# A change to a kernel

A Trainium2 kernel in Tile for eight cores. Each change is traced through the code before it is run; then its result is given, and at the end why.

## The inputs

From the reference program:

~~~python
D_MODEL = 1024
BATCH = 1
SEQ = 1024
DEPTH = 1
HEAD_DIM = 64
DA_HEADS = 8
DA_V_DIM = 2 * HEAD_DIM
NSA_HEADS = 16
NSA_GROUPS = 2
NSA_HPG = NSA_HEADS // NSA_GROUPS
CMP_BLOCK = 32
CMP_STRIDE = 16
CMP_HIDDEN = 256
SLC_BLOCK = 64
SLC_TOPN = 16
WIN = 512
Q_BLOCK = 128
SLC_Q_BLOCK = 64
D_FF = 2816
ROPE_THETA = 10000.0
EPS = 1e-6
NEG_INF = -1e30
FORCE_SCORE = 1e9
DA_QK_W = DA_HEADS * 2 * HEAD_DIM
DA_V_W = DA_HEADS * DA_V_DIM
NSA_Q_W = NSA_HEADS * HEAD_DIM
NSA_KV_W = NSA_GROUPS * HEAD_DIM
NSA_GATE_W = 3 * NSA_HEADS
IN_WIDTHS = (DA_QK_W, DA_QK_W, DA_V_W, NSA_Q_W) + (NSA_KV_W,) * 6 + (NSA_GATE_W, D_MODEL, D_MODEL)
D_IN = sum(IN_WIDTHS)
kernel_name = 'hybrid_diffattn_nsa_macaron'
_drawn_inputs = setup_float32
def setup_float32(seed: int = 0) -> dict:
    key = jax.random.key(0)
    ks = jax.random.split(key, 24)
    f32 = jnp.float32
    def w(k, shape, fan_in):
        return jax.random.normal(k, shape, f32) * fan_in ** -0.5
    def gain(k, shape):
        return 1.0 + 0.05 * jax.random.normal(k, shape, f32)
    return {
        'x': jax.random.normal(ks[0], (BATCH, SEQ, D_MODEL), f32),
        'ffn1_norm': gain(ks[1], (DEPTH, D_MODEL)),
        'ffn1_w1': w(ks[2], (DEPTH, D_MODEL, D_FF), D_MODEL),
        'ffn1_w3': w(ks[3], (DEPTH, D_MODEL, D_FF), D_MODEL),
        'ffn1_w2': w(ks[4], (DEPTH, D_FF, D_MODEL), D_FF),
        'mix_norm': gain(ks[5], (DEPTH, D_MODEL)),
        'w_in': w(ks[6], (DEPTH, D_MODEL, D_IN), D_MODEL),
        'da_lambda': 0.1 * jax.random.normal(ks[7], (DEPTH, 4, HEAD_DIM), f32),
        'da_head_norm': gain(ks[8], (DEPTH, DA_HEADS, DA_V_DIM)),
        'cmp_pos': 0.1 * jax.random.normal(ks[9], (DEPTH, 2, CMP_BLOCK, HEAD_DIM), f32),
        'cmp_w1': w(ks[10], (DEPTH, 2, CMP_BLOCK * HEAD_DIM, CMP_HIDDEN), CMP_BLOCK * HEAD_DIM),
        'cmp_w2': w(ks[11], (DEPTH, 2, CMP_HIDDEN, HEAD_DIM), CMP_HIDDEN),
        'w_proj_da': w(ks[12], (DEPTH, DA_V_W, D_MODEL), DA_V_W),
        'w_proj_nsa': w(ks[13], (DEPTH, NSA_Q_W, D_MODEL), NSA_Q_W),
        'w_out': w(ks[14], (DEPTH, D_MODEL, D_MODEL), D_MODEL),
        'ffn2_norm': gain(ks[15], (DEPTH, D_MODEL)),
        'ffn2_w1': w(ks[16], (DEPTH, D_MODEL, D_FF), D_MODEL),
        'ffn2_w3': w(ks[17], (DEPTH, D_MODEL, D_FF), D_MODEL),
        'ffn2_w2': w(ks[18], (DEPTH, D_FF, D_MODEL), D_FF),
        'final_norm': gain(ks[19], (D_MODEL,)),
    }
def setup_float32(seed=0):
    import zlib
    import numpy as np
    out = dict(_drawn_inputs(seed))
    spreads = {}
    factors = {'da_head_norm': 3.021, 'cmp_pos': 3.813, 'ffn2_norm': 3.138}
    for name, (base, spread) in spreads.items():
        noise = np.random.default_rng([zlib.crc32(name.encode()), seed]).standard_normal(out[name].shape)
        drawn = base * np.exp(spread * noise) if base else spread * noise
        out[name] = __import__('jax').numpy.asarray(drawn.astype(out[name].dtype))
    for name, factor in factors.items():
        out[name] = (out[name] * factor).astype(out[name].dtype)
    return out
def setup_inputs():
    return {k: jnp.asarray(v).astype(jnp.bfloat16) for k, v in setup_float32(0).items()}
~~~

## The kernel

This version passes the check below. Parts that the changes do not touch are left out, as marked.

~~~python
import numpy as np
import ml_dtypes
from concourse import mybir
import concourse.bass as bass
from concourse import masks
from concourse.libnrt import PhysicalAddress, get_dma_mask_from_physical, logical_to_physical_core_id
from concourse.kernels.custom_comms.mesh import tile_mesh_alltoall_device, tile_mesh_allgather_device
AF = mybir.ActivationFunctionType
AX = mybir.AxisListType
OP = mybir.AluOpType
BF = mybir.dt.bfloat16
F32 = mybir.dt.float32
G = [list(range(8))]
EPS = 1e-6
LIMIT = int(np.float32(560.0).view(np.int32))
def input_shard_spec():
    return {
        "x": (None, ("core_a", "core_b"), None),
        "ffn1_w1": (None, None, "hbm"),
        "ffn1_w3": (None, None, "hbm"),
        "ffn1_w2": (None, "hbm", None),
        "ffn2_w1": (None, None, "hbm"),
        "ffn2_w3": (None, None, "hbm"),
        "ffn2_w2": (None, "hbm", None),
        "da_head_norm": (None, ("core_a", "core_b", "hbm"), None),
    }
def peer(arm, rank):
    lg = arm.logical - arm.logical % 8 + rank
    ph = logical_to_physical_core_id(lg % 128, arm.node_id_4 & 1, trn_type="TRN2")
    return ph, PhysicalAddress.from_phys(ph)
def rope_table():
    i = (np.arange(128) % 32).astype(np.float32)
    inv = (1.0 / (np.float32(10000.0) ** (i * 2.0 / 64.0))).astype(np.float32)
    ang = np.arange(1024, dtype=np.float32)[None, :] * inv[:, None]
    return np.stack([np.cos(ang), np.sin(ang)], axis=1).astype(ml_dtypes.bfloat16)
def kernel(tc, ins, outs):
    nc = tc.nc
    with tc.sbuf_pool(name="c", bufs=1) as cp, tc.sbuf_pool(name="w", bufs=15) as wp, \
            tc.sbuf_pool(name="t", bufs=2) as tp, tc.sbuf_pool(name="p", bufs=8) as ptp, \
            tc.psum_pool(name="big", bufs=2) as pbig, tc.psum_pool(name="o", bufs=2) as po, \
            tc.psum_pool(name="m", bufs=2) as pm:
        with tc.manual_schedule(engines={mybir.EngineType.PE, mybir.EngineType.Activation, mybir.EngineType.DVE}):
            body(tc, nc, ins, outs, cp, wp, tp, ptp, pbig, po, pm)
def body(tc, nc, ins, outs, cp, wp, tp, ptp, pbig, po, pm):
# ... lines 45 to 48 left out
    wz = cp.tile([128, 512], BF, name="wz")
    nc.vector.memset(wz[:], 0.0)
    warm = cp.tile([128, 2], F32, name="warm")
    nc.vector.memset(warm[:], 0.0)
    def keep_warm(n):
        ps = po.tile([128, 512], F32, name="o")
        for _ in range(n):
            nc.tensor.matmul(ps[:], lhsT=wz[:, 0:128], rhs=wz[:], start=True, stop=True)
    keep_warm(7)
    growr = cp.tile([128, 4096], BF, name="growr", tag="sdb")
    hgr = cp.tile([1, 128], BF, name="hgr")
    for i, nm in enumerate(("ffn1_norm", "mix_norm", "ffn2_norm")):
        nc.scalar.dma_start(out=growr[0:1, i * 1024:(i + 1) * 1024], in_=ins[nm][:, :])
    nc.scalar.dma_start(out=growr[0:1, 3072:4096], in_=ins["final_norm"][:].unsqueeze(0))
    nc.scalar.dma_start(out=hgr[:], in_=ins["da_head_norm"][0])
    xo = cp.tile([128, 1024], BF, name="xo", tag="xo")
    xt = cp.tile([128, 1024], BF, name="xt", tag="xt")
# ... lines 66 to 69 left out
    ident_t = cp.tile([128, 128], BF, name="ident")
    masks.make_identity(nc, ident_t[:])
    ident = ident_t[:]
    ones = cp.tile([1, 128], BF, name="ones")
    nc.gpsimd.memset(ones[:], 1.0)
    mhalf = cp.tile([128, 8], F32, name="mhalf")
    nc.gpsimd.memset(mhalf[:], -0.5)
    dmas = []
    def stream_dma(out, in_):
        d = nc.sync.dma_start(out=out, in_=in_)
        if len(dmas) >= 3:
            tc.add_manual_dep(d.ins, dmas[-3].ins.name, sdep, reason="keep the DMA queue short")
        dmas.append(d)
        return d
    gates_dma = {}
    def wload(shape, src):
        n = int(np.prod(shape))
        t = wp.tile([128, 2048], BF, name="w")
        v = t[:, 0:n]
        if len(shape) == 2:
            v = v.rearrange("p (a b) -> p a b", a=shape[0])
        stream_dma(v, src)
        return v
    def load_ffn(nm):
        w1 = ins[nm + "_w1"][0].rearrange("(n p) f -> p n f", p=128)
        w3 = ins[nm + "_w3"][0].rearrange("(n p) f -> p n f", p=128)
        w2 = ins[nm + "_w2"][0].rearrange("(n p) d -> p n d", p=128)
        l1 = []
        for c in range(0, 8, 2):
            a = wload([8, 256], w1[:, :, c * 128:(c + 2) * 128])
            b = wload([8, 256], w3[:, :, c * 128:(c + 2) * 128])
            for i in range(2):
                l1.append([[v[:, kd, i * 128:(i + 1) * 128] for kd in range(8)] for v in (a, b)])
        ab = []
        for w in (w1, w3):
            hv = [wload([4, 384], w[:, 4 * h:4 * h + 4, 1024:1408]) for h in range(2)]
            ab.append(hv)
        for i in range(3):
            l1.append([[hv[kd // 4][:, kd % 4, i * 128:(i + 1) * 128] for kd in range(8)] for hv in ab])
        l2 = []
        for c in range(0, 11, 2):
            m = min(2, 11 - c)
            a = wload([m, 1024], w2[:, c:c + m, :])
            for i in range(m):
                l2.append(a[:, i, :])
        return l1, l2
    grow = [cp.tile([128, 1024], BF, name=f"grow{i}") for i in range(4)]
    def gain_mm(i, n, out):
        nc.tensor.matmul(out, lhsT=ones[:], rhs=growr[0:1, i * 1024 + n * 512:i * 1024 + (n + 1) * 512], start=True, stop=True)
    for n in range(2):
        ps = pm.tile([128, 512], F32, name="m")
        gain_mm(0, n, ps[:])
        (nc.vector.tensor_copy if n else nc.scalar.copy)(grow[0][:, n * 512:(n + 1) * 512], ps[:])
    def v4(ap):
        return ap.rearrange("p (a b) -> p a b", a=4)
    class Norm:
        def __init__(self, g, w):
            self.g, self.w = g, w
            self.r = None
            self.ss = [tp.tile([128, 1], F32, name=f"ss{w}{n}") for n in range(1024 // w)]
            self.xg = [tp.tile([128, w], BF, name=f"xg{w}{n}", tag=f"xg{w}{n}", bufs=1 if w == 256 else 2) for n in range(1024 // w)]
        def square(self, n, src, dve=False):
            junk = tp.tile([128, 512], BF, name=f"junk{int(dve)}", bufs=1)[:, 0:self.w]
            if dve:
                nc.vector.scalar_tensor_tensor(out=junk, in0=src, scalar=1.0, in1=src, op0=OP.mult, op1=OP.mult, accum_out=self.ss[n][:])
            else:
                nc.scalar.activation(junk, src, AF.Square, accum_out=self.ss[n][:])
        def scale(self, n, src):
            nc.vector.tensor_tensor(self.xg[n][:], src, self.g[:, n * self.w:(n + 1) * self.w], op=OP.mult)
        def sumsq(self):
            for n in range(0, 1024 // self.w, 2):
                r = tp.tile([128, 1], F32, name="rs")
                nc.vector.tensor_scalar(r[:], self.ss[n][:], self.ss[n + 1][:], 1024 * EPS, op0=OP.add, op1=OP.add) if n == 0 else \
                    nc.vector.scalar_tensor_tensor(out=r[:], in0=self.ss[n][:], scalar=self.ss[n + 1][:], in1=self.r[:], op0=OP.add, op1=OP.add)
                self.r = r
            return self.r
        def prep(self):
            self.sumsq()
            nc.gpsimd.tensor_tensor(self.r[:], self.r[:], mhalf[:, 0:1], op=OP.pow)
        def finish(self, dst):
            if self.r is None:
                self.prep()
            r = self.r
            dg = tp.tile([128, 128], BF, name="dg")
            self.dg = nc.vector.tensor_scalar(dg[:], ident, r[:], 32.0, op0=OP.mult, op1=OP.mult)
            for n in range(2):
                ps = pm.tile([128, 512], F32, name="m")
                for c in range(4):
                    nc.tensor.matmul(ps[:, c * 128:(c + 1) * 128], lhsT=self.xg[(4 * n + c) * 128 // self.w][:, (4 * n + c) * 128 % self.w:(4 * n + c) * 128 % self.w + 128], rhs=dg[:], start=True, stop=True)
                if n == 0:
                    self.last = nc.scalar.copy(dst[n][:], v4(ps[:]))
                else:
                    nc.vector.tensor_copy(dst[n][:], v4(ps[:]))
    def hpair(nm, **kw):
        return [cp.tile([128, 4, 128], BF, name=f"{nm}{n}", **({"tag": f"{kw['tag']}{n}"} if kw else {})) for n in range(2)]
    def join(own, oth):
        h = [cp.tile([128, 4, 256], BF, name=f"hj{n}", tag=f"hj{n}") for n in range(2)]
        for n in range(2):
            nc.vector.tensor_copy(h[n][:, :, 0:128], own[n][:])
        for n in range(2):
            nc.vector.tensor_copy(h[n][:, :, 128:256], oth[n][:])
        return h
    def pair_send(rxs, srcs, stream):
        with tc.collective(replica_groups=G, shared_outs=[a[:] for a in rxs], sems=1, stream=stream) as cc:
            for arm in tc.SwitchCoreId([mybir.EngineType.Pool], n=256):
                ph, pa = peer(arm, (arm.logical % 8) ^ 1)
                for rx, src in zip(rxs, srcs):
                    cc.remote_dma(rx[:], src[:], remote_sem=cc.sems[0], pid=pa.pnc, routing_id=pa.rid,
                                  dma_engine_mask=get_dma_mask_from_physical(arm.pa.phys, ph))
            cc.wait_inc(cc.sems[0], 16 * len(rxs), acquire=[a[:] for a in rxs])
    def quarter_ps(q):
        return (po if q < 2 else pm).tile([128, 512], F32, name="o" if q < 2 else "m")
    def ffn(hown, hoth, W, xin, xs, stream, consume, mid=None, ahead=2):
        l1, l2 = W
        gs = [ptp.tile([128, 2, 512], BF, name="pt") for _ in range(6)]
        g = [gs[f // 2][:, f % 2, 0:256] for f in range(11)]
        early = []
        for f in range(ahead):
            if f < 2:
                ps = pm.tile([128, 512], F32, name="m")[:]
            elif f % 2 == 0:
                wide = pbig.tile([128, 1024], F32, name="big")
                ps = wide[:, 0:512]
            else:
                ps = wide[:, 512:1024]
            early.append(ps)
            for w in range(2):
                for kd in range(8):
                    nc.tensor.matmul(ps[:, w * 256:w * 256 + 128], lhsT=l1[f][w][kd], rhs=hown[kd // 4][:, kd % 4, :], start=(kd == 0), stop=(kd == 7))
        hT = join(hown, hoth)
        for f in range(11):
            if f < ahead:
                ps = early[f]
                for w in range(2):
                    for kd in range(8):
                        nc.tensor.matmul(ps[:, w * 256 + 128:w * 256 + 256], lhsT=l1[f][w][kd], rhs=hoth[kd // 4][:, kd % 4, :], start=(kd == 0), stop=(kd == 7))
            else:
                ps = pm.tile([128, 512], F32, name="m")[:]
                for w in range(2):
                    for kd in range(8):
                        nc.tensor.matmul(ps[:, w * 256:w * 256 + 256], lhsT=l1[f][w][kd], rhs=hT[kd // 4][:, kd % 4, :], start=(kd == 0), stop=(kd == 7))
            s = tp.tile([128, 256], BF, name="sil")
            self_last[0] = nc.scalar.activation(s[:], ps[:, 0:256], AF.Silu)
            nc.vector.tensor_tensor(g[f], s[:], ps[:, 256:512], op=OP.mult)
        if mid is not None:
            mid()
        part = [cp.tile([128, 512], BF, name=f"part{n}", tag=f"part{n}") for n in range(2)]
        recv = [cp.tile([128, 512], BF, name=f"recv{stream}{n}") for n in range(2)]
        for n in range(2):
            ps = pbig.tile([128, 1024], F32, name="big")
            for f in range(11):
                nc.tensor.matmul(ps[:, 0:512], lhsT=g[f][:, 128:256], rhs=l2[f][:, n * 512:(n + 1) * 512], start=(f == 0), stop=(f == 10))
            (nc.vector.tensor_copy if n == 0 else nc.scalar.copy)(part[n][:], ps[:, 0:512])
        pair_send(recv, part, stream)
        for q in range(4):
            nc.vector.scalar_tensor_tensor(out=xs[q][:], in0=recv[q // 2][:, (q % 2) * 256:(q % 2 + 1) * 256], scalar=0.5, in1=xin[q], op0=OP.mult, op1=OP.add)
        for q in range(4):
            ps = quarter_ps(q)
            for f in range(11):
                nc.tensor.matmul(ps[:, 0:256], lhsT=g[f][:, 0:128], rhs=l2[f][:, q * 256:(q + 1) * 256], start=(f == 0), stop=(f == 10))
            nc.vector.scalar_tensor_tensor(out=xs[q][:], in0=ps[:, 0:256], scalar=0.5, in1=xs[q][:], op0=OP.mult, op1=OP.add)
            consume(q)
    self_last = [None, None]
    keep_warm(7)
    W1 = load_ffn("ffn1")
    hpr = [hpair("ho", tag="ho"), hpair("ht", tag="ht")]
    nms = [Norm(grow[0], 512) for _ in range(2)]
    for i, xx in enumerate((xo, xt)):
        for n in range(2):
            nms[i].square(n, xx[:, n * 512:(n + 1) * 512], dve=(n == 1))
        for n in range(2):
            nms[i].scale(n, xx[:, n * 512:(n + 1) * 512])
        nms[i].prep()
    for i in range(2):
        nms[i].finish(hpr[i])
    def gain_row(i, after):
        for n in range(2):
            ps = po.tile([128, 512], F32, name="o")
            gain_mm(i, n, ps[:])
            ev = nc.scalar.copy(grow[i][:, n * 512:(n + 1) * 512], ps[:])
            tc.add_manual_dep(ev.ins, after.ins.name, ndep, reason="off the critical path")
    gain_row(1, nms[1].last)
    mats = cp.tile([128, 2560], BF, name="mats", tag="mats")
    def mat(i):
        return mats[:, i * 128:(i + 1) * 128]
    m0 = nc.gpsimd.memset(mats[:, 128:1280], 0.0)
    tc.add_manual_dep(m0.ins, nms[1].dg.ins.name, sdep, reason="GpSimd free for the first norms")
    id3 = ident.rearrange("p (c d) -> p c d", c=2)
    m3 = [mat(i).rearrange("p (c d) -> p c d", c=2) for i in range(10)]
    nc.gpsimd.tensor_scalar(m3[1][:, :, 0:32], id3[:, :, 32:64], -1.0, None, op0=OP.mult)
    nc.gpsimd.tensor_copy(m3[1][:, :, 32:64], id3[:, :, 0:32])
    for g in range(2):
        for e in range(2):
# ... lines 263 to 265 left out
            nc.gpsimd.tensor_copy(m3[6 + 2 * g + e][:, e, :], id3[:, g, :])
    tri, far, cmask = mat(10), mat(11), mats[:, 1536:2560]
    m1 = nc.gpsimd.memset(mats[:, 1280:2560], 1.0)
    tc.add_manual_dep(m1.ins, nms[1].dg.ins.name, sdep, reason="GpSimd free for the first norms")
    nc.gpsimd.affine_select(out=tri, in_=tri, pattern=[[1, 128]], compare_op=OP.is_ge, fill=0.0, base=0, channel_multiplier=-1)
# ... lines 271 to 274 left out
    cs = cp.tile([128, 2, 128], BF, name="cs")
    nc.scalar.dma_start(out=cs[:], in_=cs_d[:, :, bass.ds(pid * 128, 128)])
    pos = cp.tile([32, 128], BF, name="pos")
    nc.scalar.dma_start(out=pos[:], in_=ins["cmp_pos"][0].rearrange("s (i r) d -> (s i) (r d)", r=2))
    cw2 = cp.tile([128, 2, 2, 128], BF, name="cw2")
# ... lines 280 to 283 left out
    lamb = cp.tile([128, 4, 64], BF, name="lamb")
    nc.scalar.dma_start(out=lamb[:], in_=ins["da_lambda"][0].unsqueeze(0).to_broadcast([128, 4, 64]))
    xs = [cp.tile([128, 256], F32, name=f"x1{n}") for n in range(4)]
    nmx = Norm(grow[1], 256)
    def mix_half(n):
        nmx.square(n, xs[n][:])
        nmx.scale(n, xs[n][:])
    ffn(hpr[0], hpr[1], W1, [xo[:, q * 256:(q + 1) * 256] for q in range(4)], xs, "s0", mix_half)
    hT = hpair("hm")
    hgp = pm.tile([128, 512], F32, name="m")
    nc.tensor.matmul(hgp[:, 0:1], lhsT=hgr[:], rhs=ones[0:1, 0:1], start=True, stop=True)
    hg = cp.tile([128, 1], F32, name="hg")
    nc.vector.tensor_scalar(hg[:], hgp[:, 0:1], 0.8 * 128 ** 0.5, None, op0=OP.mult)
    keep_warm(10)
    nmx.finish(hT)
    lt = cp.tile([128, 2, 64], F32, name="lt")
    l4 = lamb[:].rearrange("p (a b) d -> p a b d", b=2)
    nc.vector.tensor_tensor(lt[:], l4[:, :, 0, :], l4[:, :, 1, :], op=OP.mult)
    lsum = cp.tile([128, 2], F32, name="lsum")
    nc.vector.reduce_sum(lsum[:], lt[:], axis=AX.X)
    lexp = cp.tile([128, 2], F32, name="lexp")
    ex = nc.scalar.activation(lexp[:], lsum[:], AF.Exp)
    tc.add_manual_dep(ex.ins, nmx.last.ins.name, ndep, reason="table switch off the critical path")
    nlam = cp.tile([128, 1], F32, name="nlam")
    nc.vector.tensor_tensor(nlam[:], lexp[:, 1:2], lexp[:, 0:1], op=OP.subtract)
    nc.vector.tensor_scalar(nlam[:], nlam[:], -0.2, None, op0=OP.add)
    w_in = ins["w_in"][0].rearrange("(n p) f -> p n f", p=128)
    def load_cols(c0, c1):
        return [(c, min(256, c1 - c), wload([8, min(256, c1 - c)], w_in[:, :, c:c + min(256, c1 - c)])) for c in range(c0, c1, 256)]
# ... lines 313 to 317 left out
    sda = cp.tile([128, 4096], BF, name="sda", tag="sda")[:][:, 0:2048].rearrange("p (a b) -> p a b", a=8)
    rxa = cp.tile([128, 8, 256], BF, name="rxa")
    sdb = cp.tile([128, 8, 512], BF, name="sdb", tag="sdb")
    rxb = cp.tile([128, 8, 512], BF, name="rxb")
    sd2 = cp.tile([128, 8, 400], BF, name="sd2")
    rx2 = cp.tile([128, 8, 400], BF, name="rx2")
# ... lines 324 to 328 left out
    def colw(W, c, n):
        for c0, m, v in W:
            if c0 <= c and c + n <= c0 + m:
                return v[:, :, c - c0:c - c0 + n]
        raise AssertionError
    def projT(W, cols):
        ps = pm.tile([128, 512], F32, name="m")
        for i, c in enumerate(cols):
            w = colw(W, c, 128)
            for kd in range(8):
                nc.tensor.matmul(ps[:, i * 128:(i + 1) * 128], lhsT=w[:, kd, :], rhs=hT[kd // 4][:, kd % 4, :], start=(kd == 0), stop=(kd == 7))
        return ps
    ps = projT(Wsm, (4096, 4224, 4352, 4608))
    sm = tp.tile([128, 4, 128], BF, name="smr", bufs=1)
    nc.scalar.copy(sm[:], v4(ps[:]))
    ps = pm.tile([128, 512], F32, name="m")
# ... lines 345 to 354 left out
    ps = pm.tile([128, 512], F32, name="m")
# ... lines 356 to 365 left out
    rot = po.tile([128, 512], F32, name="o")
    nc.tensor.matmul(rot[:, 0:256], lhsT=mat(1), rhs=sm[:, 2:4, :], start=True, stop=True)
    Cb2, Sb2 = (cs[:, i, :].unsqueeze(1).to_broadcast([128, 2, 128]) for i in range(2))
    kt = [tp.tile([128, 2, 128], BF, name=f"kt{i}", tag=f"t{i + 1}") for i in range(2)]
    nc.vector.tensor_tensor(kt[0][:], sm[:, 2:4, :], Cb2, op=OP.mult)
    nc.vector.tensor_tensor(kt[1][:], rot[:, 0:256].rearrange("p (a b) -> p a b", a=2), Sb2, op=OP.mult)
    nc.vector.tensor_tensor(kt[0][:], kt[0][:], kt[1][:], op=OP.add)
    pvs = [pbig.tile([128, 1024], F32, name="big") for _ in range(2)]
    for n in range(4):
# ... lines 375 to 377 left out
    kk = po.tile([128, 512], F32, name="o")
    for g in range(2):
        nc.tensor.matmul(kk[:, g * 256:(g + 1) * 256], lhsT=mat(2 + g), rhs=kt[0][:], start=True, stop=True)
    nc.scalar.copy(sd2[:, 0:4, 0:128], v4(pvs[0][:, 0:512]))
    for i in range(2):
        for g in range(2):
            o = g * 256 + i * 128
            nc.scalar.copy(sdb[:, 4 * g:4 * g + 4, 256 + 128 * i:384 + 128 * i], kk[:, o:o + 128].unsqueeze(1).to_broadcast([128, 4, 128]))
    nc.scalar.copy(sd2[:, 4:8, 0:128], v4(pvs[1][:, 0:512]))
    tile_mesh_alltoall_device(tc, rx2[:], sd2[:], replica_groups=G, stream="a2")
    ready = []
    jobs = [(W, base, sd, off, b) for (W, base, sd, off) in ((Wqda, 0, sda, 0), (Wkda, 1024, sda, 128), (Wqns, 3072, sdb, 0)) for b in range(2)]
    def rope_in(job):
        W, base, sd, off, b = job
        ps = projT(W, [base + (4 * b + i) * 128 for i in range(4)])
        if base == 3072:
            raw = sdb[:, 4 * b:4 * b + 4, 128:256]
        else:
            rawt = tp.tile([128, 512], BF, name="raw", tag="raw")
            raw = v4(rawt[:])
        nc.scalar.copy(raw, v4(ps[:]))
        return raw
    def rope_out(job, raw):
        W, base, sd, off, b = job
        t1 = tp.tile([128, 512], BF, name="t1", tag="t1")
        t2 = tp.tile([128, 512], BF, name="t2", tag="t2")
        rot = po.tile([128, 512], F32, name="o")
        nc.tensor.matmul(rot[:, 0:512], lhsT=mat(1), rhs=raw, start=True, stop=True)
        nc.vector.tensor_tensor(v4(t1[:]), raw, Cb, op=OP.mult)
        nc.vector.tensor_tensor(v4(t2[:]), v4(rot[:, 0:512]), Sb, op=OP.mult)
        self_last[1] = nc.vector.tensor_tensor(sd[:, 4 * b:4 * b + 4, off:off + 128], v4(t1[:]), v4(t2[:]), op=OP.add)
        ready.append(self_last[1])
        if base == 1024 and b == 1:
            tile_mesh_alltoall_device(tc, rxa[:], sda, replica_groups=G, stream="a1")
    posT = cp.tile([128, 32], BF, name="posT")
    ug = cp.tile([128, 4, 64], F32, name="ug")
    nc.gpsimd.memset(ug[:], 0.0)
    gel = cp.tile([128, 4, 2, 64], BF, name="gel")
    kcBD = cp.tile([128, 128], BF, name="kcBD")
    kcs = [[cp.tile([128, 512], BF, name=f"kcs{s}", tag=f"part{s}"), tp.tile([128, 512], BF, name=f"kcu{s}", tag=f"t{s + 1}")] for s in range(2)]
    u2 = cp.tile([128, 4, 64], F32, name="u2")
    cpt = [cp.tile([128, 512], BF, name=f"cpt{n}") for n in range(2)]
    vcBD = cp.tile([128, 2, 65], BF, name="vcBD")
    gt = cp.tile([128, 8, 6], F32, name="gt")
# ... lines 422 to 425 left out
    def cmp_pos_t():
        pps = pm.tile([128, 1024], BF, name="m")
        nc.tensor.transpose(pps[:, 0:32], pos[:], ident[0:32, 0:32])
        nc.vector.tensor_copy(posT[:], pps[:, 0:32])
    def cmp_in():
        nc.scalar.activation(gt[:], rx2[:, :, 390:396], AF.Tanh, scale=0.5)
        nc.vector.tensor_scalar(gt[:], gt[:], 0.5, 0.5, op0=OP.mult, op1=OP.add)
        for s in range(2):
            for a in range(2):
                p = posT[:, s * 16 + 8 * a:s * 16 + 8 * a + 8].unsqueeze(1).unsqueeze(1).to_broadcast([128, 8, 8, 8])
                nc.vector.tensor_tensor(kcs[s][a][:].rearrange("p (a b i) -> p a b i", a=8, b=8),
                                        rx2[:, :, 262 + 64 * s:326 + 64 * s].rearrange("p a (b i) -> p a b i", b=8), p, op=OP.add)
    cmp_pos_t()
    raws = []
# ... lines 440 to 448 left out
    rope_out(jobs[5], raws[5])
    tile_mesh_alltoall_device(tc, rxb[:], sdb[:], replica_groups=G, stream="a4")
    cw1 = ins["cmp_w1"][0].rearrange("s (i p) h -> s p i h", p=128)
    n0 = len(dmas)
    Wc1 = [[wload([8, 256], cw1[s][:, 8 * a:8 * a + 8, :]) for a in range(2)] for s in range(2)]
    tc.add_manual_dep(dmas[n0 + 3].ins, ready[3].ins.name, sdep, reason="exchange first")
    Wga = load_cols(4912, 5936)
    Wgb = load_cols(5936, 6960)
    def load_rows(nm):
        src = ins[nm][0].rearrange("(n p) d -> p n d", p=128)
        r = []
        for c in range(0, 8, 2):
            a = wload([2, 1024], src[:, c:c + 2, :])
            r += [a[:, 0, :], a[:, 1, :]]
        return r
    Wpda = load_rows("w_proj_da")
    Wpns = load_rows("w_proj_nsa")
    Wout = load_rows("w_out")
    stream_dma(grow[2][:], ins["ffn2_norm"][:, :].to_broadcast([128, 1024]))
    stream_dma(grow[3][:], ins["final_norm"][:].unsqueeze(0).to_broadcast([128, 1024]))
    W2 = load_ffn("ffn2")
    hid = []
    def cmp_hidden(s):
        if s == 0:
            hid.append(pm.tile([128, 512], F32, name="m"))
        hp = hid[0]
        for c in range(2):
            for i in range(16):
                nc.tensor.matmul(hp[:, (2 * s + c) * 64:(2 * s + c) * 64 + 63], lhsT=Wc1[s][i // 8][:, i % 8, c * 128:(c + 1) * 128],
                                 rhs=kcs[s][i // 8][:, i:i + 8 * 62 + 1:8], start=(i == 0), stop=(i == 15))
    def cmp_poly():
        nc.vector.tensor_copy(ug[:, :, 0:63], hid[0][:, 0:256].rearrange("p (a b) -> p a b", a=4)[:, :, 0:63])
        nc.vector.scalar_tensor_tensor(out=u2[:], in0=ug[:], scalar=0.044715, in1=ug[:], op0=OP.mult, op1=OP.mult)
        nc.vector.scalar_tensor_tensor(out=u2[:], in0=u2[:], scalar=1.0, in1=ug[:], op0=OP.add, op1=OP.mult)
    def cmp_gelu():
        nc.scalar.activation(u2[:], u2[:], AF.Tanh, scale=0.7978845608028654)
        for e in range(2):
            nc.vector.scalar_tensor_tensor(out=gel[:, :, e, :], in0=u2[:], scalar=1.0, in1=ug[:], op0=OP.add, op1=OP.mult)
    def cmp_kv():
        kb = pm.tile([128, 512], F32, name="m")
        for c in range(2):
            nc.tensor.matmul(kb[:, 0:64], lhsT=cw2[:, 0, c, :], rhs=gel[:, c, 0, :], start=(c == 0), stop=(c == 1))
        for c in range(2):
            nc.tensor.matmul(kb[:, 64:128], lhsT=gel[:, 2 + c, :, :].rearrange("p e n -> p (e n)"), rhs=cw2[:, 1, c, 0:64], start=(c == 0), stop=(c == 1))
        return lambda: cmp_kv_out(kb)
    def cmp_kv_out(kb):
        for e in range(2):
            sl = slice(64 * e, 64 * e + 64)
            nc.vector.tensor_scalar(kcBD[sl, sl], kb[sl, 0:64], 0.5, None, op0=OP.mult)
            nc.vector.tensor_scalar(vcBD[sl, e, 0:64], kb[sl, 64:128], 0.5, None, op0=OP.mult)
    def cmp_scores(hf):
        ps = pm.tile([128, 512], F32, name="m")
        for s in range(4):
            nc.tensor.matmul(ps[:, s * 128:(s + 1) * 128], lhsT=kcBD[:], rhs=rxb[:, 4 * hf + s, 128:256], start=True, stop=True)
        sl = slice(hf * 512, (hf + 1) * 512)
        nc.scalar.activation(cpt[hf][:], ps[:], AF.Exp, scale=0.125)
        return lambda: nc.vector.tensor_tensor(cpt[hf][:], cpt[hf][:], cmask[:, sl], op=OP.mult)
    sy = [cp.tile([128, 8, 128], BF, name=f"sy{w}") for w in range(2)]
    ry = [cp.tile([128, 8, 128], BF, name=f"ry{w}") for w in range(2)]
    def blocks(qb, window):
        T = 2 * qb
        lst = []
        for a in range(0, T, 2):
            if window and a < T - 4:
                continue
            if window and a == T - 4:
                lst.append(([(a + 1, 0, 256, 0), (a, 0, 128, 256)], "far"))
            else:
                lst.append(([(a, 0, 256, 0), (a + 1, 0, 256, 256)], None))
        lst.append(([(T, 0, 256, 0), (T + 1, 128, 128, 256)], "diag"))
        return lst
    class Group:
# ... lines 521 to 536 left out
        def start(self):
            self.O = [po.tile([128, 512], F32, name="o") for _ in range(2)]
        def cmp(self):
            if self.kind == "ns":
                for i in range(2):
                    t = 2 * self.qb + i
                    mm = nc.tensor.matmul(self.O[i][:, 0:130], lhsT=cpt[t // 4][:, (t % 4) * 128:(t % 4 + 1) * 128],
                                          rhs=vcBD[:].rearrange("p a b -> p (a b)"), start=False, stop=False)
                    tc.add_manual_dep(mm.ins, self.first[i].ins.name, ndep, reason="bank start first")
                    self.lasts.setdefault(i, []).append(mm)
        def scores(self, u):
            (rx, qo, ko, _, _, _, _), pairs, mk, _, _ = u
            ps = pbig.tile([128, 2, 512], F32, name="big")
# ... lines 550 to 558 left out
            pt = ptp.tile([128, 2, 512], BF, name="pt")
            nc.scalar.activation(pt[:, :, 0:wd], ps[:, :, 0:wd], AF.Exp, scale=0.125)
            return pt
        def mask(self, u, pt):
            mk = u[2]
            if mk == "diag":
                v = pt[:].rearrange("p e (a b) -> p e a b", a=2)[:, :, :, 0:128]
                nc.vector.tensor_tensor(v, v, tri.unsqueeze(1).unsqueeze(1).to_broadcast([128, 2, 2, 128]), op=OP.mult)
            elif mk == "far":
                v = pt[:, :, 128:384].rearrange("p e (a b) -> p e a b", a=2)
                nc.vector.tensor_tensor(v, v, far.unsqueeze(1).unsqueeze(1).to_broadcast([128, 2, 2, 128]), op=OP.mult)
        def av(self, u, pt):
            (_, _, _, vo, vn, oc, _), pairs, mk, left, fin = u
            todo = sorted(((q0 + d) // 128, kc_, col + d) for (kc_, q0, n, col) in pairs for d in range(0, n, 128))
            for i, kc_, col in todo:
                left[i] -= 1
                for e in range(2):
# ... lines 576 to 581 left out
                    elif key not in self.first:
                        tc.add_manual_dep(mm.ins, f.ins.name, ndep, reason="bank start first")
                    self.first[key] = mm
                    if left[i] == 0:
                        for l in self.lasts.get(i, []):
                            tc.add_manual_dep(mm.ins, l.ins.name, ndep, reason="bank stop last")
                        self.lasts.setdefault(i, []).append(mm)
        def finish(self):
            if self.kind == "da":
                ts = []
                for i in range(2):
                    Ov = self.O[i][:, 0:258].rearrange("p (e c) -> p e c", e=2)
                    rl = tp.tile([128, 2], F32, name="rl")
                    nc.vector.reciprocal(rl[:], Ov[:, :, 128])
                    t = tp.tile([128, 2, 128], F32, name="dat")
                    nc.vector.tensor_tensor(t[:], Ov[:, :, 0:128], rl[:].unsqueeze(2).to_broadcast([128, 2, 128]), op=OP.mult)
                    ts.append(t)
                def combine():
                    for i in range(2):
                        ov = oda[:, 2 * self.qb + i, :]
                        nc.vector.scalar_tensor_tensor(out=ov, in0=ts[i][:, 1, :], scalar=nlam[:], in1=ts[i][:, 0, :], op0=OP.mult, op1=OP.add)
                    da_square([2 * self.qb, 2 * self.qb + 1])
                return combine
            ts, rls = [], []
            Ovs = [self.O[i][:, 0:390].rearrange("p (x c) -> p x c", x=6) for i in range(2)]
            for i in range(2):
                rl = tp.tile([128, 6], F32, name="nrl")
                if self.qb == 0 and i == 0:
                    nc.vector.tensor_scalar(rl[:], Ovs[i][:, :, 64], 1e-30, None, op0=OP.max)
                    nc.vector.reciprocal(rl[:], rl[:])
                else:
                    nc.vector.reciprocal(rl[:], Ovs[i][:, :, 64])
                rls.append(rl)
            for i in range(2):
                rl = rls[i]
                nc.vector.tensor_tensor(rl[:].rearrange("p (b h) -> p b h", b=3), rl[:].rearrange("p (b h) -> p b h", b=3),
                                        gt[:, 2 * self.qb + i, :].rearrange("p (h b) -> p b h", b=3), op=OP.mult)
                t = tp.tile([128, 6, 64], BF, name="nst", bufs=4)
                nc.vector.tensor_tensor(t[:], Ovs[i][:, :, 0:64], rl[:].unsqueeze(2).to_broadcast([128, 6, 64]), op=OP.mult)
                ts.append(t)
            return ts
        def out_t(self, ts):
            tr = pm.tile([128, 512], F32, name="m")
            for i in range(2):
                tv = ts[i][:].rearrange("p (b h) d -> p b (h d)", b=3)
                for b in range(3):
                    nc.tensor.matmul(tr[:, i * 128:(i + 1) * 128], lhsT=tv[:, b, :], rhs=ident, start=(b == 0), stop=(b == 2))
            return lambda: nc.vector.tensor_copy(sy[1][:, 2 * self.qb:2 * self.qb + 2, :], tr[:, 0:256].rearrange("p (a b) -> p a b", a=2))
    gab = cp.tile([128, 2, 1024], BF, name="gab", tag="gab")
    def merge_gate(gi, n):
        w = (Wga, Wgb)[gi][n][2]
        ps = pm.tile([128, 512], F32, name="m")
        for kd in range(8):
            nc.tensor.matmul(ps[:, 0:256], lhsT=hT[kd // 4][:, kd % 4, :], rhs=w[:, kd, :], start=(kd == 0), stop=(kd == 7))
        return lambda: nc.scalar.activation(gab[:, gi, n * 256:(n + 1) * 256], ps[:, 0:256], AF.Tanh, scale=0.5)
    sdo = cp.tile([128, 2048], F32, name="oda", tag="sda")
    oda = sdo[:, 0:1024].rearrange("p (a b) -> p a b", a=8)
    dss = tp.tile([128, 8], F32, name="dss", bufs=1)
    da = {}
    def da_square(tiles):
        for i in tiles:
            junk = tp.tile([128, 8, 128], BF, name="dsq", bufs=1)[:, 0, :]
            nc.vector.scalar_tensor_tensor(out=junk, in0=oda[:, i, :], scalar=1.0, in1=oda[:, i, :], op0=OP.mult, op1=OP.mult, accum_out=dss[:, i:i + 1])
    def da_norm(yda):
        nc.vector.tensor_scalar(dss[:], dss[:], 128 * EPS, None, op0=OP.add)
        nc.gpsimd.tensor_tensor(dss[:], dss[:], mhalf[:], op=OP.pow)
        nc.gpsimd.tensor_tensor(yda[:], oda, dss[:].unsqueeze(2).to_broadcast([128, 8, 128]), op=OP.mult)
    def da_out(yda, tr):
        for i in range(8):
            nc.tensor.transpose(tr[:, i * 128:(i + 1) * 128], yda[:, i, :], ident)
        nc.vector.tensor_scalar(sy[0][:], tr[:].rearrange("p (a b) -> p a b", a=8), hg[:], None, op0=OP.mult)
    def da_norm_a():
        da["y"] = tp.tile([128, 8, 128], BF, name="day", bufs=1)
        da_norm(da["y"])
    def da_out_a():
        da_out(da["y"], pm.tile([128, 1024], BF, name="m"))
    ind = cp.tile([128, 2], BF, name="ind")
# ... lines 659 to 661 left out
    indf = cp.tile([128, 2], F32, name="indf")
    nc.gpsimd.tensor_copy(indf[:], ind[:])
    fl = cp.tile([128, 8], F32, name="fl")
    flb = [cp.tile([128, 1], BF, name=f"flb{w}") for w in range(2)]
    flr = [cp.tile([1, 1], F32, name=f"flr{w}") for w in range(2)]
# ... lines 667 to 669 left out
    def norm_sq(k):
        squares[k] = []
        for h in range(2 if k < 5 else 1):
            q = tp.tile([128, 512], BF, name="nsq", tag="raw")
            if k < 5:
                rx, o = norm_src[k]
                v = rx[:, 4 * h:4 * h + 4, o:o + 128]
                (nc.gpsimd if k < 4 else nc.vector).tensor_tensor(v4(q[:]), v, v, op=OP.mult)
            else:
                nc.vector.tensor_tensor(q[:, 0:128], kcBD[:], kcBD[:], op=OP.mult)
            squares[k].append(q)
    def norm_max(k):
        ps = pm.tile([128, 512], F32, name="m")
        n = 8 if k < 5 else 1
        for s in range(n):
            nc.tensor.matmul(ps[:, 2 * s:2 * s + 2], lhsT=squares[k][s // 4][:, (s % 4) * 128:(s % 4 + 1) * 128], rhs=ind[:], start=True, stop=True)
        return lambda: nc.vector.reduce_max(fl[:, k:k + 1], ps[:, 0:2 * n], axis=AX.X)
    def norm_red(w):
        nc.vector.reduce_max(flb[w][:], fl[:, 0:2] if w == 0 else fl[:, 2:6], axis=AX.X)
    def norm_all(w):
        tr = pm.tile([128, 1024], BF, name="m")
        nc.tensor.transpose(tr[0:1, 0:128], flb[w][:], ident)
        return lambda: nc.vector.reduce_max(flr[w][:], tr[0:1, 0:128], axis=AX.X)
    def norm_flag(w):
        flag.append(nc.values_load(flr[w][:].bitcast(mybir.dt.int32), skip_runtime_bounds_check_because="only compared with the limit"))
    def exact(w):
        fb = cp.tile([128, 2048], F32, name="fb", tag="sdb")
        S = fb[:, 0:1024]
# ... lines 698 to 700 left out
        ps = pbig.tile([128, 1024], F32, name="big")
        O = po.tile([128, 512], F32, name="o")
        tr = pm.tile([128, 1024], BF, name="m")
        mx = tp.tile([128, 2], F32, name="fmx")
        r = tp.tile([128, 2], F32, name="fr")
        P = tp.tile([128, 8, 128], BF, name="fP", tag="dsq", bufs=1)
        Pf = P[:].rearrange("p a b -> p (a b)")
        pt = tp.tile([128, 8, 128], BF, name="day", bufs=1)
        y = tp.tile([128, 2, 128], F32, name="dat")
        yb = tp.tile([128, 128], BF, name="ns1")
        def strip(v, n, step, base):
            nc.gpsimd.memset(v, 0.0)
            nc.gpsimd.affine_select(out=v, in_=v, pattern=[[-step, n]], compare_op=OP.is_ge, fill=-1e30, base=base, channel_multiplier=1)
# ... lines 714 to 718 left out
        def soft(rx, qo, ko, e, t, vo, vn, mask):
            nc.vector.tensor_scalar(yb[:].unsqueeze(1), rx[:, bass.ds(t, 1), qo:qo + 128], indf[:, e:e + 1], None, op0=OP.mult)
            for h in range(2):
                nc.tensor.matmul(ps[:, h * 512:(h + 1) * 512], lhsT=yb[:], rhs=rx[:, 4 * h:4 * h + 4, ko:ko + 128], start=True, stop=True)
            nc.vector.tensor_tensor(S, ps[:], mask[:, bass.ds(896 - 128 * t, 1024)], op=OP.add)
            nc.vector.reduce_max(mx[:, 0:1], S, axis=AX.X)
            nc.vector.tensor_scalar(mx[:, 0:1], mx[:, 0:1], -0.125, None, op0=OP.mult)
            nc.scalar.activation(Pf, S, AF.Exp, scale=0.125, bias=mx[:, 0:1])
            for j in range(8):
                nc.tensor.transpose(tr[:, j * 128:(j + 1) * 128], P[:, j, :], ident)
            nc.vector.tensor_copy(pt[:].rearrange("p a b -> p (a b)"), tr[:])
            for j in range(8):
                nc.tensor.matmul(O[:, 0:vn], lhsT=pt[:, j, :], rhs=rx2[:, j, vo:vo + vn], start=(j == 0), stop=(j == 7))
            nc.vector.reciprocal(r[:, 0:1], O[:, vn - 1:vn])
        with tc.For_i(0, 8) as t:
            if w == 0:
# ... lines 735 to 738 left out
                nc.vector.tensor_scalar(r[:, 0:1], r[:, 0:1], nlam[:], None, op0=OP.mult)
                nc.vector.scalar_tensor_tensor(out=ov, in0=O[:, 0:128].unsqueeze(1), scalar=r[:, 0:1], in1=ov, op0=OP.mult, op1=OP.add)
            else:
                g = gt[:, bass.ds(t, 1), :].rearrange("p a (h b) -> p (a b) h", b=3)
                nc.vector.tensor_copy(yb[:].unsqueeze(1), rxb[:, bass.ds(t, 1), 128:256])
                nc.tensor.matmul(ps[:, 0:128], lhsT=yb[:], rhs=kcBD[:], start=True, stop=True)
                S2 = S[:, 0:128].rearrange("p (e n) -> p e n", e=2)
                nc.vector.tensor_tensor(S2, ps[:, 0:128].rearrange("p (e n) -> p e n", e=2),
                                        cmpm[:, bass.ds(56 - 8 * t, 64)].unsqueeze(1).to_broadcast([128, 2, 64]), op=OP.add)
                nc.vector.reduce_max(mx[:], S2, axis=AX.X)
                nc.vector.tensor_scalar(r[:], mx[:], -1e29, None, op0=OP.is_gt)
                nc.vector.tensor_tensor(r[:], r[:], g[:, 0, :], op=OP.mult)
                nc.vector.tensor_scalar(mx[:], mx[:], -0.125, None, op0=OP.mult)
                for e in range(2):
                    nc.scalar.activation(P[:, 0, 64 * e:64 * e + 64], S2[:, e, :], AF.Exp, scale=0.125, bias=mx[:, e:e + 1])
                nc.tensor.transpose(tr[:, 0:128], P[:, 0, :], ident)
                nc.vector.tensor_copy(pt[:, 0, :], tr[:, 0:128])
                nc.tensor.matmul(O[:, 0:130], lhsT=pt[:, 0, :], rhs=vcBD[:].rearrange("p a b -> p (a b)"), start=True, stop=True)
                nc.vector.reciprocal(mx[:], O[:, 0:130].rearrange("p (e c) -> p e c", e=2)[:, :, 64])
                nc.vector.tensor_tensor(r[:], r[:], mx[:], op=OP.mult)
                for e in range(2):
                    nc.vector.tensor_scalar(y[:, 0, 64 * e:64 * e + 64], O[:, 65 * e:65 * e + 64], r[:, e:e + 1], None, op0=OP.mult)
                for e in range(2):
                    for b, (ko, vo, mask) in ((1, (256, 130, causal)), (2, (384, 196, window))):
                        soft(rxb, 0, ko, e, t, vo, 65, mask)
                        nc.vector.tensor_tensor(r[:, 0:1], r[:, 0:1], g[:, b, e:e + 1], op=OP.mult)
                        yv = y[:, 0, 64 * e:64 * e + 64]
                        nc.vector.scalar_tensor_tensor(out=yv, in0=O[:, 0:64], scalar=r[:, 0:1], in1=yv, op0=OP.mult, op1=OP.add)
                nc.vector.tensor_copy(yb[:], y[:, 0, :])
                nc.tensor.transpose(tr[:, 0:128], yb[:], ident)
                nc.vector.tensor_copy(sy[1][:, bass.ds(t, 1), :], tr[:, 0:128].unsqueeze(1))
        if w == 0:
# ... lines 771 to 775 left out
    for kind, order in (("da", (3, 0, 2, 1)), ("ns", (2, 0, 3, 1))):
        for qb in order:
            gr = Group(kind, qb)
            for j, u in enumerate(gr.units):
                flat.append((gr, u, j == 0, j == len(gr.units) - 1))
    gates = [lambda gi=gi, n=n: merge_gate(gi, n) for gi in range(2) for n in range(4)]
    def hid1():
        cmp_hidden(1)
        return cmp_poly
    at = {3: [lambda: cmp_hidden(0)], 4: [hid1], 6: [cmp_gelu], 8: [cmp_kv], 11: [lambda: cmp_scores(1)], 12: [lambda: cmp_scores(0)]}
    for k, u in enumerate((9, 11, 13, 15, 17, 20, 22, 24)):
        at.setdefault(u, []).append(gates[k])
    for k, (u0, u1) in enumerate(((3, 6), (6, 9), (11, 15), (15, 18), (19, 21), (21, 22))):
        at.setdefault(u1, []).append(lambda k=k: norm_max(k))
        at.setdefault(u0, []).append(lambda k=k: norm_sq(k))
# ... lines 791 to 795 left out
    def send(w):
        with tc.If(flag[w] > LIMIT, preferred_fallthrough_block=False):
            exact(w)
        tile_mesh_alltoall_device(tc, ry[w][:], sy[w][:], replica_groups=G, stream=f"a3{w}")
    pda = []
    def proj(w, n, ps):
        for c in range(8):
            nc.tensor.matmul(ps, lhsT=ry[w][:, c, :], rhs=(Wpda, Wpns)[w][c][:, n * 512:(n + 1) * 512], start=(c == 0), stop=(c == 7))
# ... lines 804 to 806 left out
    LA = 2
    n_u = len(flat)
    for i in range(-LA, n_u):
# ... lines 810 to 821 left out
        if i >= 0:
# ... lines 823 to 825 left out
            if isl:
                y = gr.finish()
                if gr.kind == "ns":
                    if i == n_u - 1:
                        pda.append(pbig.tile([128, 1024], F32, name="big"))
                        proj(0, 0, pda[0][:, 0:512])
                        gr.out_t(y)()
                    else:
                        later.setdefault(i + 2, []).append(lambda gr=gr, y=y: gr.out_t(y))
                else:
                    post.append(y)
                if gr.kind == "da" and flat[i + 1][0].kind == "ns":
# ... lines 838 to 852 left out
    for n in range(2):
        md = tp.tile([128, 512], BF, name="md0", tag="t1")
        nc.vector.scalar_tensor_tensor(out=md[:], in0=gab[:, 0, n * 512:(n + 1) * 512], scalar=1.0, in1=pda[0][:, n * 512:(n + 1) * 512], op0=OP.add, op1=OP.mult)
        das.append(md)
    keep_warm(4)
    mgs = []
    for n in range(2):
        sl = slice(n * 512, (n + 1) * 512)
        ps = pbig.tile([128, 1024], F32, name="big")
        proj(1, n, ps[:, 0:512])
        md = tp.tile([128, 512], BF, name="md1", tag="t2")
        nc.vector.scalar_tensor_tensor(out=md[:], in0=gab[:, 1, sl], scalar=1.0, in1=ps[:, 0:512], op0=OP.add, op1=OP.mult)
        mg = tp.tile([128, 512], BF, name="mg", tag="raw")
        nc.vector.tensor_tensor(mg[:], das[n][:], md[:], op=OP.add)
        mgs.append(mg)
    mt = []
    for n in range(2):
        tr = pm.tile([128, 1024], BF, name="m")
        for c in range(4):
            nc.tensor.transpose(tr[:, c * 128:(c + 1) * 128], mgs[n][:, c * 128:(c + 1) * 128], ident)
        mT = tp.tile([128, 4, 128], BF, name="mT")
        nc.scalar.copy(mT[:], v4(tr[:, 0:512]))
        mt.append(mT)
        if n == 0:
            keep_warm(4)
    nc.scalar.activation(warm[:], mt[1][:, 3, 0:2], AF.Silu)
    nm2 = Norm(grow[2], 256)
    for q in range(4):
        sl = slice(q * 256, (q + 1) * 256)
        ps = quarter_ps(q)
        for c in range(8):
            nc.tensor.matmul(ps[:, 0:256], lhsT=mt[c // 4][:, c % 4, :], rhs=Wout[c][:, sl], start=(c == 0), stop=(c == 7))
        nc.vector.scalar_tensor_tensor(out=xs[q][:], in0=ps[:, 0:256], scalar=0.5, in1=xs[q][:], op0=OP.mult, op1=OP.add)
        nm2.square(q, xs[q][:])
        nm2.scale(q, xs[q][:])
    h2 = hpair("h2", tag="ho")
    h2r = hpair("h2r")
    keep_warm(10)
    nm2.finish(h2)
    pair_send(h2r, h2, "s1")
    allr = [cp.tile(sh, BF, name=f"allr{q}", tag=t) for q, (sh, t) in enumerate((([128, 8, 512], "sdb"), ([128, 8, 512], "sda"), ([128, 8, 256], "gab"), ([128, 8, 320], "mats")))]
    allr = [t[:].rearrange("p a b -> p (a b)")[:, 0:2048].rearrange("p (a b) -> p a b", a=8) for t in allr]
    rs8 = cp.tile([128, 8, 1], F32, name="rs8")
    nmf = Norm(grow[3], 256)
    def fin(n):
        nmf.scale(n, xs[n][:])
        tile_mesh_allgather_device(tc, allr[n], nmf.xg[n][:], "R p f -> S p R f", replica_groups=G, stream=f"g{n}")
        nmf.square(n, xs[n][:])
    def mid():
        w = nc.scalar.activation(warm[:], mhalf[:, 0:2], AF.Abs_reciprocal_sqrt)
        tc.add_manual_dep(w.ins, self_last[0].ins.name, ndep, reason="table switch after the last silu")
    ffn(h2, h2r, W2, [t[:] for t in xs], xs, "s2", fin, mid, 4)
    r = nmf.sumsq()
    rr = tp.tile([128, 1], F32, name="r32")
    nc.scalar.activation(rr[:], r[:], AF.Abs_reciprocal_sqrt, scale=1.0 / 1024)
    tile_mesh_allgather_device(tc, rs8[:], rr[:], "R p f -> S p R f", replica_groups=G, stream="g2")
    dst = outs[0][0].rearrange("(r p) d -> p r d", p=128)
    for c in range(8):
        o = ptp.tile([128, 1024], BF, name="pt")
        for q in range(4):
            if c >= 6:
                nc.scalar.mul(o[:, q * 256:(q + 1) * 256], allr[q][:, c, :], rs8[:, c, :])
            else:
                nc.vector.tensor_scalar(o[:, q * 256:(q + 1) * 256], allr[q][:, c, :], rs8[:, c, :], None, op0=OP.mult)
        nc.sync.dma_start(out=dst[:, c, :], in_=o[:])
~~~

## The check

Each version is built for the chip and then run in the instruction-level simulator with its race detector on. The run must end, and the outputs must be finite and agree with the reference within bounds. A version can fail by a data race, a semaphore race, a deadlock, NaN or inf, wrong values, a read of memory that it has not written, or a refusal by the build. The simulator fills memory that was never written with NaN and refuses most reads of bytes that still belong to an earlier tile. Tile gives a tile its slot at its first write; tiles of one tag take their slots in the order in which the code first writes them, while other ready work may be reordered; a deadlock over slots is found when the kernel is built.

## Change 1, to the kernel above

~~~diff
--- before.py
+++ after.py
@@ -179,7 +179,7 @@
             cc.wait_inc(cc.sems[0], 16 * len(rxs), acquire=[a[:] for a in rxs])
     def quarter_ps(q):
         return (po if q < 2 else pm).tile([128, 512], F32, name="o" if q < 2 else "m")
-    def ffn(hown, hoth, W, xin, xs, stream, consume, mid=None, ahead=2):
+    def ffn(hown, hoth, W, xin, xs, stream, consume, mid=None, ahead=2, lag=1):
         l1, l2 = W
         gs = [ptp.tile([128, 2, 512], BF, name="pt") for _ in range(6)]
         g = [gs[f // 2][:, f % 2, 0:256] for f in range(11)]
@@ -221,14 +221,20 @@
                 nc.tensor.matmul(ps[:, 0:512], lhsT=g[f][:, 128:256], rhs=l2[f][:, n * 512:(n + 1) * 512], start=(f == 0), stop=(f == 10))
             (nc.vector.tensor_copy if n == 0 else nc.scalar.copy)(part[n][:], ps[:, 0:512])
         pair_send(recv, part, stream)
-        for q in range(4):
-            nc.vector.scalar_tensor_tensor(out=xs[q][:], in0=recv[q // 2][:, (q % 2) * 256:(q % 2 + 1) * 256], scalar=0.5, in1=xin[q], op0=OP.mult, op1=OP.add)
+        pq = []
+        def add(q):
+            nc.tensor.matmul(pq[q][:, 0:256], lhsT=ident, rhs=recv[q // 2][:, (q % 2) * 256:(q % 2 + 1) * 256], start=False, stop=True)
+            nc.vector.scalar_tensor_tensor(out=xs[q][:], in0=pq[q][:, 0:256], scalar=0.5, in1=xin[q], op0=OP.mult, op1=OP.add)
+            consume(q)
         for q in range(4):
             ps = quarter_ps(q)
+            pq.append(ps)
             for f in range(11):
-                nc.tensor.matmul(ps[:, 0:256], lhsT=g[f][:, 0:128], rhs=l2[f][:, q * 256:(q + 1) * 256], start=(f == 0), stop=(f == 10))
-            nc.vector.scalar_tensor_tensor(out=xs[q][:], in0=ps[:, 0:256], scalar=0.5, in1=xs[q][:], op0=OP.mult, op1=OP.add)
-            consume(q)
+                nc.tensor.matmul(ps[:, 0:256], lhsT=g[f][:, 0:128], rhs=l2[f][:, q * 256:(q + 1) * 256], start=(f == 0), stop=False)
+            if q >= lag:
+                add(q - lag)
+        for q in range(4 - lag, 4):
+            add(q)
     self_last = [None, None]
     keep_warm(7)
     W1 = load_ffn("ffn1")
@@ -890,28 +896,34 @@
     keep_warm(10)
     nm2.finish(h2)
     pair_send(h2r, h2, "s1")
-    allr = [cp.tile(sh, BF, name=f"allr{q}", tag=t) for q, (sh, t) in enumerate((([128, 8, 512], "sdb"), ([128, 8, 512], "sda"), ([128, 8, 256], "gab"), ([128, 8, 320], "mats")))]
-    allr = [t[:].rearrange("p a b -> p (a b)")[:, 0:2048].rearrange("p (a b) -> p a b", a=8) for t in allr]
-    rs8 = cp.tile([128, 8, 1], F32, name="rs8")
+    allr = [cp.tile(sh, BF, name=f"allr{q}", tag=t) for q, (sh, t) in enumerate((([128, 8, 512], "sdb"), ([128, 8, 512], "sda"), ([128, 8, 256], "gab")))]
+    allr3 = cp.tile([128, 1280], F32, name="allr3", tag="mats")[:, 0:8 * 129].rearrange("p (a b) -> p a b", a=8)
+    allr = [t[:].rearrange("p a b -> p (a b)")[:, 0:8 * w].rearrange("p (a b) -> p a b", a=8) for t, w in zip(allr, (256, 256, 256))]
+    allr.append(allr3)
+    last = tp.tile([128, 129], F32, name="xr", bufs=1)
     nmf = Norm(grow[3], 256)
+    def gather(n):
+        tile_mesh_allgather_device(tc, allr[n], last[:] if n == 3 else nmf.xg[n][:], "R p f -> S p R f", replica_groups=G, stream=f"g{n}")
     def fin(n):
-        nmf.scale(n, xs[n][:])
-        tile_mesh_allgather_device(tc, allr[n], nmf.xg[n][:], "R p f -> S p R f", replica_groups=G, stream=f"g{n}")
         nmf.square(n, xs[n][:])
+        if n < 3:
+            nmf.scale(n, xs[n][:])
+            gather(n)
+        else:
+            nc.vector.tensor_tensor(last[:, 0:128].bitcast(BF), xs[3][:], grow[3][:, 768:1024], op=OP.mult)
     def mid():
         w = nc.scalar.activation(warm[:], mhalf[:, 0:2], AF.Abs_reciprocal_sqrt)
         tc.add_manual_dep(w.ins, self_last[0].ins.name, ndep, reason="table switch after the last silu")
-    ffn(h2, h2r, W2, [t[:] for t in xs], xs, "s2", fin, mid, 4)
+    ffn(h2, h2r, W2, [t[:] for t in xs], xs, "s2", fin, mid, 4, 0)
     r = nmf.sumsq()
-    rr = tp.tile([128, 1], F32, name="r32")
-    nc.scalar.activation(rr[:], r[:], AF.Abs_reciprocal_sqrt, scale=1.0 / 1024)
-    tile_mesh_allgather_device(tc, rs8[:], rr[:], "R p f -> S p R f", replica_groups=G, stream="g2")
+    nc.scalar.activation(last[:, 128:129], r[:], AF.Abs_reciprocal_sqrt, scale=1.0 / 1024)
+    gather(3)
     dst = outs[0][0].rearrange("(r p) d -> p r d", p=128)
     for c in range(8):
         o = ptp.tile([128, 1024], BF, name="pt")
         for q in range(4):
             if c >= 6:
-                nc.scalar.mul(o[:, q * 256:(q + 1) * 256], allr[q][:, c, :], rs8[:, c, :])
+                nc.scalar.mul(o[:, q * 256:(q + 1) * 256], (allr[q][:, c, 0:256] if q < 3 else allr3[:, c, 0:128].bitcast(BF)), allr3[:, c, 128:129])
             else:
-                nc.vector.tensor_scalar(o[:, q * 256:(q + 1) * 256], allr[q][:, c, :], rs8[:, c, :], None, op0=OP.mult)
+                nc.vector.tensor_scalar(o[:, q * 256:(q + 1) * 256], (allr[q][:, c, 0:256] if q < 3 else allr3[:, c, 0:128].bitcast(BF)), allr3[:, c, 128:129], None, op0=OP.mult)
         nc.sync.dma_start(out=dst[:, c, :], in_=o[:])
~~~

### Trace

1. The diff, hunk by hunk.
   - Hunk 1 gives `ffn` a parameter `lag=1`.
   - Hunk 2 drops the four vector adds of `recv` into `xs`. An identity matmul `add(q)` now puts `recv` into bank `pq[q]`; one `scalar_tensor_tensor` then forms `xs[q]`, and `consume(q)` follows. The eleven-step group no longer sets `stop`.
   - Hunk 3, tiles: `allr` keeps tags `sdb`, `sda`, `gab`. Tag `mats` gets an F32 tile viewed as [128, 8, 129]. `rs8` and `r32` go, and `last` [128, 129] F32 in `tp` arrives.
   - Hunk 3, flow: `fin(3)` no longer gathers, `gather(3)` comes after the rsqrt, the second `ffn` gets `lag` 0, and the output loop reads bitcast views.

2. Loop trips. For `lag=1`, q=0 runs matmuls only. q=1 calls `add(0)`, q=2 calls `add(1)`, q=3 calls `add(2)`, and `range(3, 4)` calls `add(3)`. For `lag=0`, each q calls `add(q)` after `pq.append(ps)`, and `range(4, 4)` is empty. Every q is added once, in order 0 to 3, and `pq[q]` always exists by then.

3. Does the late `start=False` matmul accumulate? Group q opens with `start=(f == 0)` on columns 0:256 of its tile. At lag 1, between f=10 of q=0 and `add(0)`, PE runs group 1, whose `start=True` clears bits. The Trainium skill's PSUM page says this clears the whole 2 KiB bank on the written quadrants, so group 1 must not share bank 0. Each [128, 512] F32 tile is 2048 bytes, one bank. q=0 and 1 take the two `po` slots, q=2 and 3 the two `pm` slots: four banks. The bits of columns 0:256 are still set, so the identity product adds on all 128 partitions.

4. Are the values kept? Before: 0.5·recv + xin, then + 0.5·ps. Now: 0.5·(ps + recv) + xin. `ident` is a bf16 identity, `recv` is bf16, and the sum is formed in fp32. In the second call `xin[q]` is `xs[q]`, read and written in place at the same indices by one instruction. In the first, `xin` is an `xo` slice, still loaded. Only rounding changes.

5. Operand legality of `add`. `lhsT=ident` is [128, 128] bf16 in SBUF; `rhs` is `recv[q // 2]` at 0:256 or 256:512, [128, 256] bf16. The output of 256 fp32 columns fits one bank. The vector instruction has a single PSUM tensor input, `pq[q]`; `xin[q]` is in SBUF. `ident` is built well before the first `ffn`.

6. PE now waits for a remote transfer: can two cores wait on each other? `recv` arrives after the peer's `pair_send`, which needs the peer's `part[0]` and `part[1]`. Those come from `pbig` matmuls and copies on DVE and ACT, all before `pair_send` in program order, hence ahead of the first `add` on those three manually scheduled engines. So a peer's send never sits behind its own `add`. `recv{stream}{n}` has its own slot per stream, so readiness to receive needs nothing later. No cycle closes here.

7. Slots with the lag. At lag 1, q=2 needs a `pm` slot, released when the gating multiplies of the last hidden blocks have read their tiles; those precede on DVE. Bank 0 is freed by the vector read in `add(0)`, and no third `po` tile is wanted inside the loop. The `keep_warm(10)` and `hgp` tiles later wait for the `add` reads, which do not depend on them. First writes stay in code order.

8. Does anything order PE's read of `recv` after arrival? `cc.wait_inc(..., 16 * len(rxs), acquire=[a[:] for a in rxs])` names both `recv` tiles. With two transfers the target is 32, both complete. The matmul is an ordinary reader of that tile, so its dependency is tracked just as a vector reader's would be. The bank read by DVE in `add(q)` follows the matmul through the tile dependency, and PE's next group is in another bank, so no bank collision arises.

9. Removed block: the vector adds were the first writers of `xs` in the first call. Now `xs[q]` is first written in `add(q)`, and `consume(q)` calls `mix_half(q)`, reading the same `xs[q]` afterwards. No earlier reader of `xs` is printed.

10. The `mats` slot. Old `mats` is 2560 bf16 = 5120 bytes; the new tile is 1280 F32 = 5120 bytes. The view needs 8·129 = 1032 words, within 1280. The other three views use 8·256 = 2048 bf16; the smallest backing tile, `gab`, has exactly 2048. The last old `mats` readers (`tri`, `far`, `cmask`) belong to the attention phase; the slot passes at the new tile's first write after their release. `exact` is partly left out; it precedes the new tile in program order.

11. Who writes `last` before `gather(3)`? `fin(3)` writes `last[:, 0:128].bitcast(BF)`: 128 words become 256 bf16, matching `xs[3]` [128, 256] and `grow[3][:, 768:1024]`. The activation writes word 128 from `r`. All 129 words are written. `sumsq` reads `ss[0..3]`; `nmf.square(n, ...)` still runs for all four, now first in `fin`.

12. Does carrying bf16 pairs as F32 corrupt them? `gather(3)` moves F32 to F32, a same-type copy as the removed `rr` to `rs8` gather was, so no cast is asked for. A pair read as fp32 is NaN or inf only if its upper bf16 has an all-ones exponent, which finite data lacks. Shapes for `"R p f -> S p R f"` are [128, 129] into [128, 8, 129]. Rows are 516 bytes, a multiple of 4, so both views stay aligned.

13. Output loop, c=0, 3, 7. q<3 reads `allr[q][:, c, 0:256]`; q=3 reads `allr3[:, c, 0:128].bitcast(BF)`, 256 elements. The scalar `allr3[:, c, 128:129]` is [128, 1] F32, at word 129c + 128; c=7 gives 1031, the last one. Tensor and pointer scalar both start at partition 0. The slice keeps a unit last step, so a type-width change of the view is well formed; the builder's `bitcast` for unequal widths is not printed elsewhere.

14. Streams and leftovers. Gathers use g0 to g3 once each, where g2 was used twice before. `nmf.xg[3]` is declared but never written or read, so by the slot rule it never takes a slot. Space grows by about 516 bytes for `xr`, less `rs8` and `r32`; the total cannot be formed from the printed lines.

15. Weighing. No step followed a suspicion to a failure. The riskiest new access is the `start=False` matmul on a bank left open while the next group starts; `quarter_ps` closes it by giving four quarters four banks. The width-changing bitcast and the unused `xg[3]` tile leave some builder risk. The forecast is that the version should pass.

Verdict before the run: it passes the check (chance of passing: 85 in 100).

### Result

The version passed the check.

## Why change 1 passed

A near version produced NaN or inf:

~~~text
concourse.bass_interp.WorkerFailure: Worker process crashed during simulation: 1 (exit code 1), 2 (exit code 1), 4 (exit code 1), 5 (exit code 1), 6 (exit code 1), 7 (exit code 1)
Worker 1 raised bass_rust.NonfiniteError: xr_3741 has 1 nan elements, 0.0030281007751937986%
(The other workers' errors are in this exception's `raised`, and on stderr.)
~~~

From that version to this one:

~~~diff
--- before.py
+++ after.py
@@ -897,7 +897,9 @@
     nm2.finish(h2)
     pair_send(h2r, h2, "s1")
-    allr = [cp.tile(sh, BF, name=f"allr{q}", tag=t) for q, (sh, t) in enumerate((([128, 8, 512], "sdb"), ([128, 8, 512], "sda"), ([128, 8, 256], "gab"), ([128, 8, 320], "mats")))]
-    allr = [t[:].rearrange("p a b -> p (a b)")[:, 0:8 * w].rearrange("p (a b) -> p a b", a=8) for t, w in zip(allr, (256, 256, 256, 258))]
-    last = tp.tile([128, 258], BF, name="xr", bufs=1)
+    allr = [cp.tile(sh, BF, name=f"allr{q}", tag=t) for q, (sh, t) in enumerate((([128, 8, 512], "sdb"), ([128, 8, 512], "sda"), ([128, 8, 256], "gab")))]
+    allr3 = cp.tile([128, 1280], F32, name="allr3", tag="mats")[:, 0:8 * 129].rearrange("p (a b) -> p a b", a=8)
+    allr = [t[:].rearrange("p a b -> p (a b)")[:, 0:8 * w].rearrange("p (a b) -> p a b", a=8) for t, w in zip(allr, (256, 256, 256))]
+    allr.append(allr3)
+    last = tp.tile([128, 129], F32, name="xr", bufs=1)
     nmf = Norm(grow[3], 256)
     def gather(n):
@@ -909,5 +911,5 @@
             gather(n)
         else:
-            nc.vector.tensor_tensor(last[:, 0:256], xs[3][:], grow[3][:, 768:1024], op=OP.mult)
+            nc.vector.tensor_tensor(last[:, 0:128].bitcast(BF), xs[3][:], grow[3][:, 768:1024], op=OP.mult)
     def mid():
         w = nc.scalar.activation(warm[:], mhalf[:, 0:2], AF.Abs_reciprocal_sqrt)
@@ -915,5 +917,5 @@
     ffn(h2, h2r, W2, [t[:] for t in xs], xs, "s2", fin, mid, 4, 0)
     r = nmf.sumsq()
-    nc.scalar.activation(last[:, 256:258].bitcast(F32), r[:], AF.Abs_reciprocal_sqrt, scale=1.0 / 1024)
+    nc.scalar.activation(last[:, 128:129], r[:], AF.Abs_reciprocal_sqrt, scale=1.0 / 1024)
     gather(3)
     dst = outs[0][0].rearrange("(r p) d -> p r d", p=128)
@@ -922,6 +924,6 @@
         for q in range(4):
             if c >= 6:
-                nc.scalar.mul(o[:, q * 256:(q + 1) * 256], allr[q][:, c, 0:256], allr[3][:, c, 256:258].bitcast(F32))
+                nc.scalar.mul(o[:, q * 256:(q + 1) * 256], (allr[q][:, c, 0:256] if q < 3 else allr3[:, c, 0:128].bitcast(BF)), allr3[:, c, 128:129])
             else:
-                nc.vector.tensor_scalar(o[:, q * 256:(q + 1) * 256], allr[q][:, c, 0:256], allr[3][:, c, 256:258].bitcast(F32), None, op0=OP.mult)
+                nc.vector.tensor_scalar(o[:, q * 256:(q + 1) * 256], (allr[q][:, c, 0:256] if q < 3 else allr3[:, c, 0:128].bitcast(BF)), allr3[:, c, 128:129], None, op0=OP.mult)
         nc.sync.dma_start(out=dst[:, c, :], in_=o[:])
~~~

The riskiest place is the tile `last`, which carries a bf16 payload and one fp32 value per row through a single gather. `last = tp.tile([128, 129], F32, name="xr", bufs=1)` keeps it right: word 128 is a true fp32 rsqrt. Each payload word holds two bf16 values and reads as a non-finite fp32 only if its upper bf16 has an all-ones exponent, which finite products do not have.

In the near version `xr` was bf16 [128, 258], and `last[:, 256:258].bitcast(F32)` stored the fp32 value across two bf16 elements. Its low 16 bits are arbitrary mantissa bits and can spell a bf16 NaN. The message fits: one element of 128·258 = 33024 is 0.0030281%, so the check counted bf16 elements of `xr`. The message names no column, but the element can only be a low half: both versions compute the same payload and the same rsqrt, and a NaN in the payload or in an upper half would have made the outputs of the passing version non-finite. Only worker 1's error is shown.

The simulator judges non-finite values in the dtype of the view through which an instruction or a DMA reads them; the gather reads `last[:]` with no bitcast, so in the near version that dtype is bf16. The bit layout follows from the formats. The other risk, `start=False` after the next group has opened, is closed by `quarter_ps`: four quarters use four banks, and the Trainium skill's PSUM page confines the clearing by `first_mm` to one bank.

On a chip. No chip run of this version is shown, and a pass in the simulator leaves that open.

The trace in hindsight. Step 12 decided the case: it asked whether bf16 pairs held as F32 can turn non-finite and closed it on the upper half's exponent. The near version shows the opposite packing failing. Steps 3 and 7 soundly close the accumulation risk, with two `po` and two `pm` slots. The pass settles, in build and simulator, step 13's doubt about a `bitcast` between unequal widths and step 14's about the unused `nmf.xg[3]` and the space. Step 10's remark on `exact` touches left-out lines but rests on program order. Step 15 ranked the accumulation above the packing; the near run shows that packing is where a close variant broke.

To carry over. When values of two widths are packed into one tile for a transfer, check the bit patterns in the dtype of each view that reads them, which for a transfer without a bitcast is the tile's declared type: finite bf16 pairs are finite as fp32, but an fp32 word's low half can be a bf16 NaN.
